# Start-up order of the Sync and Scalar queues: parameter loads moved to the ScalarE queue, and the initial semaphore charges issued after the first bulk loads

A Trainium2 kernel in raw Bass, reviewed for correctness before it was run.

## The reference

~~~python
import jax, jax.numpy as jnp
from jax import lax
import numpy as np
D_MODEL = 2048
BATCH = 1
SEQ = 256
DEPTH = 1
ATT_HEAD_DIM = 128
ATT_HEADS = D_MODEL // ATT_HEAD_DIM
ATT_KV_HEADS = ATT_HEADS // 4
ATT_GROUP = ATT_HEADS // ATT_KV_HEADS
WINDOW = 128
BLOCK = 128
ROPE_THETA = 10000.0
RWKV_HEAD_DIM = 64
RWKV_HEADS = D_MODEL // RWKV_HEAD_DIM
RWKV_DIM = RWKV_HEADS * RWKV_HEAD_DIM
DECAY_LORA = max(32, int(round(1.8 * D_MODEL ** 0.5 / 32)) * 32)
ICLR_LORA = max(32, int(round(1.8 * D_MODEL ** 0.5 / 32)) * 32)
GATE_LORA = max(32, int(round(0.6 * D_MODEL ** 0.8 / 32)) * 32)
D_FF = 4 * D_MODEL
NORM_EPS = 1e-6
GN_EPS = 64e-5
MASK_VALUE = -1e30
Q_COLS = ATT_HEADS * ATT_HEAD_DIM
KV_COLS = ATT_KV_HEADS * ATT_HEAD_DIM
SHIFT_SIZES = [RWKV_DIM, RWKV_DIM, RWKV_DIM, DECAY_LORA, DECAY_LORA, ICLR_LORA, ICLR_LORA, GATE_LORA]
SHIFT_COLS = sum(SHIFT_SIZES)
IN_SIZES = [Q_COLS, KV_COLS, KV_COLS, SHIFT_COLS, D_MODEL, D_MODEL]
IN_COLS = sum(IN_SIZES)
kernel_name = 'hybrid_swa_rwkv7_sandwich_block'
def _split(t, sizes):
    idx = [int(i) for i in np.cumsum(sizes)[:-1]]
    return jnp.split(t, idx, axis=-1)
def rms_norm(x, gain):
    x32 = x.astype(jnp.float32)
    y = x32 * lax.rsqrt(jnp.mean(x32 * x32, axis=-1, keepdims=True) + NORM_EPS)
    return (y * gain.astype(jnp.float32)).astype(x.dtype)
def rope_tables(T):
    pos = jnp.arange(T, dtype=jnp.float32)
    inv_freq = ROPE_THETA ** (-jnp.arange(0, ATT_HEAD_DIM, 2, dtype=jnp.float32) / ATT_HEAD_DIM)
    ang = pos[:, None] * inv_freq[None, :]
    return jnp.cos(ang), jnp.sin(ang)
def apply_rope(x, cos, sin):
    x1, x2 = jnp.split(x.astype(jnp.float32), 2, axis=-1)
    return jnp.concatenate([x1 * cos - x2 * sin, x2 * cos + x1 * sin], axis=-1).astype(x.dtype)
def banded_gqa_attention(q, k, v, sink):
    B, T = q.shape[0], q.shape[1]
    nb = T // BLOCK
    qb = q.reshape(B, nb, BLOCK, ATT_KV_HEADS, ATT_GROUP, ATT_HEAD_DIM)
    def windows(t):
        tp = jnp.pad(t, ((0, 0), (BLOCK, BLOCK), (0, 0), (0, 0)))
        tp = tp.reshape(B, nb + 2, BLOCK, ATT_KV_HEADS, ATT_HEAD_DIM)
        return jnp.concatenate([tp[:, :-2], tp[:, 1:-1], tp[:, 2:]], axis=2)
    kw, vw = windows(k), windows(v)
    scale = ATT_HEAD_DIM ** -0.5
    s = jnp.einsum('bnqkgd,bnskd->bnkgqs', qb, kw, preferred_element_type=jnp.float32) * scale
    qi = jnp.arange(BLOCK)[:, None]
    sj = jnp.arange(3 * BLOCK)[None, :]
    in_window = jnp.abs(sj - BLOCK - qi) <= WINDOW
    kpos = jnp.arange(nb)[:, None] * BLOCK - BLOCK + jnp.arange(3 * BLOCK)[None, :]
    in_range = (kpos >= 0) & (kpos < T)
    valid = in_window[None, :, :] & in_range[:, None, :]
    s = jnp.where(valid[None, :, None, None], s, MASK_VALUE)
    sink_col = jnp.broadcast_to(
        sink.astype(jnp.float32).reshape(ATT_KV_HEADS, ATT_GROUP)[None, None, :, :, None, None],
        s.shape[:-1] + (1,))
    p = jax.nn.softmax(jnp.concatenate([s, sink_col], axis=-1), axis=-1)[..., :-1]
    o = jnp.einsum('bnkgqs,bnskd->bnqkgd', p.astype(vw.dtype), vw, preferred_element_type=jnp.float32)
    return o.reshape(B, T, ATT_HEADS * ATT_HEAD_DIM)
def centred_token_shift(c, mu):
    prev = jnp.pad(c[:, :-1], ((0, 0), (1, 0), (0, 0)))
    nxt = jnp.pad(c[:, 1:], ((0, 0), (0, 1), (0, 0)))
    return c + mu * (0.5 * (prev + nxt) - c)
def wkv7_scan(r, decay, k, v, a_vec, b_vec, reverse):
    B = r.shape[0]
    xs = tuple(jnp.moveaxis(t, 1, 0) for t in (r, decay, k, v, a_vec, b_vec))
    S0 = jnp.zeros((B, RWKV_HEADS, RWKV_HEAD_DIM, RWKV_HEAD_DIM), jnp.float32)
    def step(S, inp):
        r_t, w_t, k_t, v_t, a_t, b_t = inp
        sa = jnp.einsum('bhij,bhj->bhi', S, a_t)
        S = S * w_t[:, :, None, :] + sa[..., None] * b_t[:, :, None, :] + v_t[..., None] * k_t[:, :, None, :]
        y = jnp.einsum('bhij,bhj->bhi', S, r_t)
        return S, y
    _, ys = lax.scan(step, S0, xs, reverse=reverse)
    return jnp.moveaxis(ys, 0, 1)
def rwkv7_direction(r, k, v, kk, wd, ad, w0, w_up, a0, a_up, k_a, reverse):
    B, T = r.shape[0], r.shape[1]
    heads = lambda t: t.reshape(B, T, RWKV_HEADS, RWKV_HEAD_DIM)
    w_log = -jax.nn.softplus(-(w0.astype(jnp.float32) + jnp.tanh(wd) @ w_up.astype(jnp.float32))) - 0.5
    decay = jnp.exp(-jnp.exp(w_log))
    a = jax.nn.sigmoid(a0.astype(jnp.float32) + ad @ a_up.astype(jnp.float32))
    k_mod = k * (1.0 + (a - 1.0) * k_a.astype(jnp.float32))
    y = wkv7_scan(heads(r), heads(decay), heads(k_mod), heads(v), -kk, kk * heads(a), reverse)
    return y, k_mod
def rwkv7_bidirectional(cols, mu, w0_fwd, w_up_fwd, w0_bwd, w_up_bwd, a0_fwd, a_up_fwd,
                        a0_bwd, a_up_bwd, g_up, k_k, k_a, r_k, ln_x_gain, ln_x_bias):
    c = centred_token_shift(cols.astype(jnp.float32), mu.astype(jnp.float32))
    r, k, v, wd_f, wd_b, ad_f, ad_b, gd = _split(c, SHIFT_SIZES)
    B, T = r.shape[0], r.shape[1]
    heads = lambda t: t.reshape(B, T, RWKV_HEADS, RWKV_HEAD_DIM)
    kk = heads(k * k_k.astype(jnp.float32))
    kk = kk / jnp.maximum(jnp.sqrt(jnp.sum(kk * kk, axis=-1, keepdims=True)), 1e-12)
    y_f, k_f = rwkv7_direction(r, k, v, kk, wd_f, ad_f, w0_fwd, w_up_fwd, a0_fwd, a_up_fwd, k_a, False)
    y_b, k_b = rwkv7_direction(r, k, v, kk, wd_b, ad_b, w0_bwd, w_up_bwd, a0_bwd, a_up_bwd, k_a, True)
    y = y_f + y_b
    mean = jnp.mean(y, axis=-1, keepdims=True)
    var = jnp.mean(jnp.square(y - mean), axis=-1, keepdims=True)
    y = ((y - mean) * lax.rsqrt(var + GN_EPS)).reshape(B, T, RWKV_DIM)
    y = y * ln_x_gain.astype(jnp.float32) + ln_x_bias.astype(jnp.float32)
    k_bonus = heads(0.5 * (k_f + k_b))
    r_k_h = r_k.astype(jnp.float32).reshape(RWKV_HEADS, RWKV_HEAD_DIM)
    bonus = jnp.sum(heads(r) * k_bonus * r_k_h, axis=-1, keepdims=True) * heads(v)
    g = jax.nn.sigmoid(gd) @ g_up.astype(jnp.float32)
    return (y + bonus.reshape(B, T, RWKV_DIM)) * g
def setup_inputs(seed: int = 0) -> dict:
    key = jax.random.key(seed)
    ks = jax.random.split(key, 26)
    f32 = jnp.float32
    nrm = lambda k, shape, scale: scale * jax.random.normal(k, shape, f32)
    gain = lambda k: 1.0 + 0.05 * jax.random.normal(k, (DEPTH, D_MODEL), f32)
    return {
        'x': jax.random.normal(ks[0], (BATCH, SEQ, D_MODEL), f32),
        'norm_pre_mix': gain(ks[1]),
        'w_in': nrm(ks[2], (DEPTH, D_MODEL, IN_COLS), D_MODEL ** -0.5),
        'mu_shift': jax.random.uniform(ks[3], (DEPTH, SHIFT_COLS), f32),
        'attn_sink': nrm(ks[4], (DEPTH, ATT_HEADS), 0.5),
        'w0_fwd': jax.random.uniform(ks[5], (DEPTH, RWKV_DIM), f32, -4.0, 0.5),
        'w_up_fwd': nrm(ks[6], (DEPTH, DECAY_LORA, RWKV_DIM), 0.1),
        'w0_bwd': jax.random.uniform(ks[7], (DEPTH, RWKV_DIM), f32, -4.0, 0.5),
        'w_up_bwd': nrm(ks[8], (DEPTH, DECAY_LORA, RWKV_DIM), 0.1),
        'a0_fwd': nrm(ks[9], (DEPTH, RWKV_DIM), 0.1),
        'a_up_fwd': nrm(ks[10], (DEPTH, ICLR_LORA, RWKV_DIM), 0.1),
        'a0_bwd': nrm(ks[11], (DEPTH, RWKV_DIM), 0.1),
        'a_up_bwd': nrm(ks[12], (DEPTH, ICLR_LORA, RWKV_DIM), 0.1),
        'g_up': nrm(ks[13], (DEPTH, GATE_LORA, RWKV_DIM), GATE_LORA ** -0.5),
        'k_k': 0.85 + nrm(ks[14], (DEPTH, RWKV_DIM), 0.05),
        'k_a': 1.0 + nrm(ks[15], (DEPTH, RWKV_DIM), 0.05),
        'r_k': nrm(ks[16], (DEPTH, RWKV_DIM), 0.1),
        'ln_x_gain': gain(ks[17]),
        'ln_x_bias': nrm(ks[18], (DEPTH, RWKV_DIM), 0.01),
        'w_out': nrm(ks[19], (DEPTH, D_MODEL, D_MODEL), D_MODEL ** -0.5),
        'norm_post_mix': gain(ks[20]),
        'norm_pre_ffn': gain(ks[21]),
        'w_ffn_up': nrm(ks[22], (DEPTH, D_MODEL, D_FF), D_MODEL ** -0.5),
        'w_ffn_down': nrm(ks[23], (DEPTH, D_FF, D_MODEL), D_FF ** -0.5),
        'norm_post_ffn': gain(ks[24]),
    }
def reference(x, norm_pre_mix, w_in, mu_shift, attn_sink, w0_fwd, w_up_fwd, w0_bwd, w_up_bwd,
              a0_fwd, a_up_fwd, a0_bwd, a_up_bwd, g_up, k_k, k_a, r_k, ln_x_gain, ln_x_bias,
              w_out, norm_post_mix, norm_pre_ffn, w_ffn_up, w_ffn_down, norm_post_ffn):
    B, T, _ = x.shape
    cos, sin = rope_tables(T)
    h = x
    for l in range(DEPTH):
        xn = rms_norm(h, norm_pre_mix[l])
        cols = xn @ w_in[l]
        q, k, v, rw_cols, gate_attn, gate_rwkv = _split(cols, IN_SIZES)
        q = apply_rope(q.reshape(B, T, ATT_KV_HEADS, ATT_GROUP, ATT_HEAD_DIM),
                       cos[None, :, None, None, :], sin[None, :, None, None, :])
        k = apply_rope(k.reshape(B, T, ATT_KV_HEADS, ATT_HEAD_DIM),
                       cos[None, :, None, :], sin[None, :, None, :])
        v = v.reshape(B, T, ATT_KV_HEADS, ATT_HEAD_DIM)
        o_attn = banded_gqa_attention(q, k, v, attn_sink[l])
        o_rwkv = rwkv7_bidirectional(rw_cols, mu_shift[l], w0_fwd[l], w_up_fwd[l], w0_bwd[l],
                                     w_up_bwd[l], a0_fwd[l], a_up_fwd[l], a0_bwd[l], a_up_bwd[l],
                                     g_up[l], k_k[l], k_a[l], r_k[l], ln_x_gain[l], ln_x_bias[l])
        merged = (jax.nn.sigmoid(gate_attn.astype(jnp.float32)) * o_attn
                  + jax.nn.sigmoid(gate_rwkv.astype(jnp.float32)) * o_rwkv)
        mix = merged.astype(x.dtype) @ w_out[l]
        h = h + rms_norm(mix, norm_post_mix[l])
        hn = rms_norm(h, norm_pre_ffn[l])
        ff = jnp.square(jax.nn.relu(hn @ w_ffn_up[l])) @ w_ffn_down[l]
        h = h + rms_norm(ff, norm_post_ffn[l])
    return h
_drawn_inputs = setup_inputs
def setup_inputs(seed=0):
    import zlib
    import numpy as np
    out = dict(_drawn_inputs(seed))
    spreads = {}
    factors = {'attn_sink': 8.0, 'a0_fwd': 2.713, 'a0_bwd': 2.847, 'k_k': 3.049, 'ln_x_bias': 8.0}
    for name, (base, spread) in spreads.items():
        noise = np.random.default_rng([zlib.crc32(name.encode()), seed]).standard_normal(out[name].shape)
        drawn = base * np.exp(spread * noise) if base else spread * noise
        out[name] = __import__('jax').numpy.asarray(drawn.astype(out[name].dtype))
    for name, factor in factors.items():
        out[name] = (out[name] * factor).astype(out[name].dtype)
    return out
~~~

## The kernel before

This version passed the check below.

Parts that the change does not touch are left out, as marked.

~~~python
from contextlib import ExitStack
import numpy as np
import concourse.bass as bass
from concourse import mybir
D = 2048
T = 256
P = 128
KT = D // P
HD = 128
KVH = 4
GRP = 4
PAIRS = D // P
DL = 96
GL = 256
FF = 4 * D
EPS = 1e-6
GN_EPS = 64e-5
DECAY_E = float(np.exp(-0.5))
P0SCALE = 2.0 ** 56
LV = 7
Q0, K0, V0 = 0, D, D + 512
SH0 = D + 1024
R0, RK0, RV0 = SH0, SH0 + D, SH0 + 2 * D
LO0 = SH0 + 3 * D
GA0 = LO0 + 4 * DL + GL
GR0 = GA0 + D
C_ID, C_GM, C_CENT, C_HALF, C_SEL = 0, 128, 640, 768, 896
C_SM = C_SEL + 2
C_END = C_SM + P
CA_COS, CA_SIN, CA_MASK, CA_END = 0, 256, 512, 1024
PARAMS_A = ["mu_shift", "w0_fwd", "w0_bwd", "a0_fwd", "a0_bwd"]
PARAMS_B = ["k_k", "k_a", "r_k", "ln_x_gain", "ln_x_bias", "norm_pre_mix", "norm_pre_ffn"]
# ... lines 33 to 73 left out
        a[:, CA_MASK + qb * T:CA_MASK + (qb + 1) * T] = np.where(np.abs(j - q) <= 128, 0.0, -1e30)
    return c, a, lm
def block_kernel(nc, I, cst_d, csa_d, lm_d, out_d):
    f32, f32r, i32 = mybir.dt.float32, mybir.dt.float32r, mybir.dt.int32
    ACT, ALU, AX = mybir.ActivationFunctionType, mybir.AluOpType, mybir.AxisListType
    w_in, w_out, w_up, w_dn = I["w_in"][0], I["w_out"][0], I["w_ffn_up"][0], I["w_ffn_down"][0]
    ctx = ExitStack()
    with ctx:
        nbuf = [0]
        def sb(name, shape, dt=f32, stack=ctx):
            return stack.enter_context(nc.sbuf_tensor(name, shape, dt))
        def sig(name, per=1):
            return Sig(ctx.enter_context(nc.semaphore(name)), per)
        raw = sb("raw", [P, 4, 2048])
        whi = sb("whi", [P, 2, 2048], f32r)
        wlo = sb("wlo", [P, 2, 2048], f32r)
        xT = sb("xT", [P, KT, 2, T], f32r)
        cst = sb("cst", [P, C_END])
        lmk = sb("lmk", [P, LV, 2, P], mybir.dt.float16)
        pA = sb("pA", [P, 112])
        pB = sb("pB", [P, 112])
        small = sb("small", [P, 64])
        cells = sb("cells", [P, 8])
        epsh = sb("epsh", [P, 4])
        diag = sb("diag", [P, 2, P])
        ident = cst[:, C_ID:C_ID + P]
        centred, ones_half, hsel = cst[:, C_CENT:C_CENT + P], cst[:, C_HALF:C_HALF + P], cst[:, C_SEL:C_SEL + 2]
        PB = [ctx.enter_context(nc.psum_tensor(f"bank{b}", [P, 512], f32)) for b in range(8)]
        mixers = ExitStack()
        mrg = sb("mrg", [P, KT, T], stack=mixers)
        lact = sb("lact", [P, 4, T], stack=mixers)
        gact = sb("gact", [P, 2, T], stack=mixers)
        muL = sb("muL", [P, 6], stack=mixers)
        raw4 = sb("raw4", [P, 4, T + 2], stack=mixers)
        zero = sb("zero", [P, P], stack=mixers)
        der = sb("der", [P, 112], stack=mixers)
        Pd = [sb(f"Pd{d}", [P, 2, P + 1], stack=mixers) for d in range(2)]
        att = ExitStack()
        xtok = sb("xtok", [P, 2, D], stack=att)
        csa = sb("csa", [P, CA_END], stack=att)
        prow = sb("prow", [P, 3, P], stack=att)
        tokA = sb("tokA", [P, 2, T], stack=att)
        tokB = sb("tokB", [P, 2, T], stack=att)
        kr = sb("kr", [P, T], stack=att)
        qr = sb("qr", [P, 2, T], stack=att)
        vf = sb("vf", [P, T], stack=att)
        vtok = sb("vtok", [P, 2, HD], stack=att)
        scm = sb("scm", [P, 2, T], stack=att)
        prb = sb("prb", [P, 2, 2, T], stack=att)
        prT = sb("prT", [P, 2, T], stack=att)
        sinkb = sb("sinkb", [P, 16], stack=att)
        sm = sb("sm", [P, 16], stack=att)
        att.close()
        rw = ExitStack()
        G = sb("G", [P, 4, 2, 4, P], stack=rw)
        CT = [sb(f"CT{c}", [P, 2, P], f32r, stack=rw) for c in range(2)]
        W = [sb(f"W{c}", [P, 2, P], f32r, stack=rw) for c in range(2)]
        TS = [sb(f"TS{c}", [P, 2, P], f32r, stack=rw) for c in range(2)]
        Dm = sb("Dm", [P, 2, 4, P], f32r, stack=rw)
        DT = sb("DT", [P, 2, 4, P], f32r, stack=rw)
        def gram_of(d, q, a):
            return G[:, a, 1 - d, q, :]
        def inverse_of(d, q):
            return DT[:, 1 - d, q, :]
        def woven(t, l, q, n):
            m = 1 << l
            whole = t[:, 0, q, :]
            return bass.AP(whole.tensor, whole.offset, [list(whole.ap[0]), [2 * m, n * P // (2 * m)], [4 * P + m, 2], [1, m]])
        def in_blocks(flat, l):
            return flat.rearrange("p (n two m) -> p n two m", two=2, m=1 << l)
        sh = sb("sh", [P, 3, T], stack=rw)
        nb = sb("nb", [P, 3, T], stack=rw)
        gt = sb("gt", [P, T], stack=rw)
        gup = sb("gup", [P, T], stack=rw)
        upw = sb("upw", [P, 4, P], stack=rw)
        upg = sb("upg", [P, 2, P], stack=rw)
        AR = [sb(f"AR{d}", [P, 2, T], stack=rw) for d in range(2)]
        kh = [sb(f"kh{d}", [P, T], stack=rw) for d in range(2)]
        ta = [sb(f"ta{d}", [P, T], stack=rw) for d in range(2)]
        dec = [sb(f"dec{d}", [P, T], stack=rw) for d in range(2)]
        tw = dec
        km = kh
        bh = ta
        kk = sb("kk", [P, T], stack=rw)
        sq = nb[:, 0, :]
        kA = sb("kA", [P, T], stack=rw)
        kB = sb("kB", [P, T], stack=rw)
        rk = sb("rk", [P, T], stack=rw)
        rep = sb("rep", [P, 2, P], stack=rw)
        Vt = sb("Vt", [P, 2, P], stack=rw)
        KB = sb("KB", [P, 4, P], stack=rw)
        rhs = sb("rhs", [P, 4, 64], f32r, stack=rw)
        U = sb("U", [P, 2, 4, 64], stack=rw)
        Sm = sb("Sm", [P, 2, P], stack=rw)
        st = sb("st", [P, 8], stack=rw)
        ysb = sb("ysb", [P, T], stack=rw)
        yc = sb("yc", [P, T], stack=rw)
        ysq = sb("ysq", [P, T], stack=rw)
        bon = sb("bon", [P, T], stack=rw)
        AS = sb("AS", [P, 2, 2, P], stack=rw)
        pl = sb("pl", [P, 2], stack=rw)
        rw.close()
        mixers.close()
        ffn = ExitStack()
        acc = sb("acc", [P, 2, D], stack=ffn)
        hres = sb("hres", [P, 2, D], stack=ffn)
        gain = sb("gain", [P, D], stack=ffn)
        sb("ahead_of_ft", [P, 72], stack=ffn)
        ft = sb("ft", [P, 8, 2, T], f32r, stack=ffn)
        fa = sb("fa", [P, 2, T], stack=ffn)
        fs = sb("fs", [P, 2, T], stack=ffn)
        junk = sb("junk", [P, 8, 512], stack=ffn)
        fin = sb("fin", [P, 2, 512], stack=ffn)
        ffn.close()
        raw_full = [sig(f"raw_full{s}") for s in range(4)]
        w_hi, w_lo, w_used, d_evac = sig("w_hi"), sig("w_lo"), sig("w_used"), sig("d_evac")
        s = {}
        for name, per in dict(
            ld_x=1, ld_c=1, ld_c2=1, ld_p=1, n_sq=8, n_st=2, n_pow=1, x_n=2, x_tp=1, x_hi=1, x_lo=1, prm_ms=1,
            prm_tp=1, prm_ev=1, exp_ms=1,
            k_r1=1, k_r=1, v_tp=1, v_tok=1, q_r1=4, q_r=4, sc=4, sc_m=4, mx=4, mx2=4, neg=4,
            ex=4, esink=4, den=4, rden=4, prn=4, p_tp=4, p_T=4, pv=4, o_ev=4,
            ga_m=4, lo_nb=1, lo_df=1, lo_sh=1, lo_act=1, lo_fin=1, drv=1, zr=1, d_cp=4,
            up_ld=1, sh_nb=1, sh_df=1, shifted=1, gate_t=1, sqd=1, ss=1, ssm=1, rs=1, rrep=1, rbc=1, nkk=1, gg=2,
            kAB=1, rkd=1, lw=1, la=1, lg=1, tws=1, decs=2, tas=1, gups=1, scan=2, inv=2, ar=2, tt=2, bhs=2, km1=2, km2=2,
            khs=2, kbs=1, t2=1, vtp=1, vts=1, gram=4, gmask=8, dt0=2, d0p=2, d0=2, ctm=12, wmm=12, wev=12,
            ddm=10, dtm=12, tse=10, dup=10, dtup=12, kbtp=1, kbs2=1, rhsm=2, rhsc=2, um=2, ue=2, resm=2, rese=2, dum=2, due=2,
            smm=1, sme=1, ym=1, ye=1, ysqs=1, var=1, vars=1, vpow=1, vrep=1, vbc=1, bonm=1, bonv=1, asc=1, plc=1,
            y1=1, y2=1, y3=1, y4=1, y5=1,
            mg_hi=1, mg_lo=1, mg_last=1, x_free=1, part=1, p_ev=1, p_add=1, o_pl=1, o_cp=1, ld_h=1, ld_g=1, m_h=1,
            h_n=2, h_tp=1, h_hi=1, h_lo=1, up_re=8, up_ad=8, up_sq=8, up_hi=8, up_lo=8, dn_acc=4, f_g=1, f_last=1, f_o=1, ld_g2=1, done=1,
        ).items():
            s[name] = sig(name, per)
        CHARGED = [w_lo, d_evac] + [s[n] for n in (
            "k_r1", "q_r1", "k_r", "q_r", "v_tp", "sc", "sc_m", "esink", "p_tp", "p_T", "o_ev", "ga_m", "lg", "y5", "due", "dum", "gg", "vars",
            "ye", "rese", "y1", "ym", "y3", "sme", "asc", "kbtp", "gate_t", "shifted", "up_sq", "up_ad", "dn_acc", "o_cp")]
        for x in CHARGED:
            x.base = 1
        U_ATT, U_GA, U_RW0, U_LO, U_RW = 0, 24, 40, 44, 46
        U_OUT = U_RW + 4 * PAIRS
        U_FF = U_OUT + 16
        EARLY = 2
        STEPS = ((2, 2), (2, 2), (2, 3), (3, 2), (3, 2), (1, 2))
        FCH = 8
        IDLE = 40
        def pair_unit(j, n):
            if isinstance(n, int) and n == 0:
                return U_RW0 + j, U_RW0 + j
            return U_RW + j, 4 * n + U_RW + j
        def raw_count(u_static):
            if u_static < U_GA:
                return 16 * (u_static // 3 + 1)
            return 16 * ((u_static - U_GA) // 4 + 1) + (16 * U_GA // 3 if u_static % 4 < 3 else 0)
        OUT = [(n, kc) for n in range(4) for kc in range(3)] + [(n, 3) for n in range(4)]
        def out_banks(n, kc):
            if n == 1 and kc == 3:
                return [PB[2], PB[7]]
            first = 0 if n < 2 else 2 * n - 1
            return PB[first:first + 2]
        def kept(b, n):
            return acc[:, b, 512 * n:512 * n + 512]
        block = ctx.enter_context(nc.Block())
        @block.sync
        def _(sp):
            def load(u_static, u_count, src, n=P, style="B"):
                slot = u_static % 4
                first_gates = isinstance(u_count, int) and u_count < U_GA + 4
                sp.wait_ge(w_lo.sem, w_lo.n(u_count - (2 if first_gates else 3)))
                if style == "B":
                    dst = raw[:, slot, :].rearrange("p (k c) -> p k c", k=KT)[:, :, 0:n]
                else:
                    dst = raw[:, slot, :].rearrange("p (k c) -> p k c", k=4)
                sp.dma_start(dst, src).then_inc(raw_full[slot].sem, 16)
            def cols(c, n=P):
                return w_in[:, bass.ds(c, n)].rearrange("(k p) c -> p k c", p=P)
            for x in CHARGED:
                sp.sem_inc(x.sem, 1)
            for b in range(2):
                sp.dma_start(xtok[:, b, :], I["x"][0][P * b:P * b + P, :]).then_inc(s["ld_x"].sem, 16)
            sp.dma_start(cst[:], cst_d).then_inc(s["ld_c"].sem, 16)
            row = 0
            sp.wait_ge(s["prm_ms"].sem, s["prm_ms"].n(1))
            mu = I["mu_shift"][0]
            n_prm = 0
            for slot, names in ((0, PARAMS_A), (1, PARAMS_B)):
                row = 0
                for name in names:
                    v = mu[0:3 * D] if name == "mu_shift" else I[name][0]
                    n = v.shape[0] // P
                    sp.dma_start(prow[row:row + n, slot, :], v.rearrange("(t c) -> t c", c=P)).then_inc(s["ld_p"].sem, 16)
                    n_prm += 1
                    row += n
            sp.dma_start(prow[0:4, 2, 0:DL], mu[3 * D:3 * D + 4 * DL].rearrange("(t c) -> t c", c=DL)).then_inc(s["ld_p"].sem, 16)
            sp.dma_start(prow[4:6, 2, :], mu[3 * D + 4 * DL:].rearrange("(t c) -> t c", c=P)).then_inc(s["ld_p"].sem, 16)
            sp.dma_start(sinkb[:], I["attn_sink"].partition_broadcast(P)[:, 0, :]).then_inc(s["ld_p"].sem, 16)
            for j in range(3):
                c = (K0, V0, Q0)[j]
                sp.dma_start(raw[:, j, :].rearrange("p (k c) -> p k c", k=KT), w_in[:, c:c + P].rearrange("(k p) c -> p k c", p=P))\
                    .then_inc(raw_full[j].sem, 16)
            sp.dma_start(csa[:], csa_d).then_inc(s["ld_c2"].sem, 16)
            sp.dma_start(lmk[:], lm_d).then_inc(s["ld_c2"].sem, 16)
            def attention_load(j, g, u, slot):
                c = (K0 + P * g, V0 + P * g)[j] if j < 2 else Q0 + P * (j - 2) + 4 * P * g
                sp.wait_ge(w_lo.sem, w_lo.n(u - 2))
                sp.dma_start(raw[:, slot, :].rearrange("p (k c) -> p k c", k=KT), cols(c)).then_inc(raw_full[slot].sem, 16)
            with sp.Fori(0, KVH - 1, 1) as i:
                for j in (3, 4, 5):
                    attention_load(j, i, 6 * i + j, j % 3)
                for j in (0, 1, 2):
                    attention_load(j, i + 1, 6 * i + 6 + j, j % 3)
            for j in (3, 4, 5):
                attention_load(j, KVH - 1, 6 * (KVH - 1) + j, j % 3)
            for j in range(4):
                load(U_GA + j, U_GA + j, cols(GA0 + P * j))
            with sp.Fori(0, 3, 1) as i:
                for j in range(4):
                    load(U_GA + j, 4 * i + 4 + U_GA + j, cols(GA0 + P * j + 4 * P + 4 * P * i))
            for j, c0 in enumerate((RK0, R0, RV0, GR0)):
                load(U_RW0 + j, U_RW0 + j, cols(c0))
            lora = [(LO0 + DL * j, DL) for j in range(4)] + [(LO0 + 4 * DL + P * j, P) for j in range(2)]
            for j, (c, n) in enumerate(lora):
                load(U_LO + j, U_LO + j, w_in[:, c:c + n].rearrange("(k p) c -> p k c", p=P), n)
            def pair_units(i):
                for j, c0 in enumerate((RK0, R0, RV0, GR0)):
                    load(U_RW + j, 4 * i + U_RW + j, cols(c0 + P * i))
            def pair_ups(i):
                if not isinstance(i, int) or i > 0:
                    sp.wait_ge(s["lg"].sem, s["lg"].before(i))
                for j, name in enumerate(("w_up_fwd", "w_up_bwd", "a_up_fwd", "a_up_bwd")):
                    sp.dma_start(upw[0:DL, j, :], I[name][0][:, bass.ds(P * i, P)]).then_inc(s["up_ld"].sem, 16)
                sp.dma_start(upg[:], I["g_up"][0][:, bass.ds(P * i, P)].rearrange("(k p) c -> p k c", p=P)).then_inc(s["up_ld"].sem, 16)
            sp.wait_ge(s["ga_m"].sem, s["ga_m"].n(16))
            sp.wait_ge(s["o_ev"].sem, s["o_ev"].n(16))
            pair_ups(0)
            pair_units(1)
            with sp.Fori(0, PAIRS - 2, 1) as i:
                pair_units(i + 2)
                pair_ups(i + 1)
            pair_ups(PAIRS - 1)
            for j, (n, kc) in enumerate(OUT):
                load(U_OUT + j, U_OUT + j, w_out[kc * 512:(kc + 1) * 512, 512 * n:512 * n + 512].rearrange("(k p) c -> p k c", p=P), style="A")
            with sp.Fori(0, FCH, 1) as i:
                for j in range(8):
                    load(U_FF + j, 16 * i + U_FF + j, w_up[:, bass.ds(P * j + 1024 * i, P)].rearrange("(k p) c -> p k c", p=P))
                for j in range(8):
                    nblk, kc = j // 2, j % 2
                    load(U_FF + 8 + j, 16 * i + U_FF + 8 + j,
                         w_dn[bass.ds(512 * kc + 1024 * i, 512), 512 * nblk:512 * nblk + 512].rearrange("(k p) c -> p k c", p=P), style="A")
            sp.wait_ge(s["m_h"].sem, s["m_h"].n(8))
            sp.dma_start(gain[:], I["norm_post_ffn"].partition_broadcast(P)[:, 0, :]).then_inc(s["ld_g2"].sem, 16)
            for b in range(2):
                for half in range(2):
                    sp.wait_ge(s["f_o"].sem, s["f_o"].n(2 * b + half + 1))
                    hs = slice(1024 * half, 1024 * half + 1024)
                    sp.dma_start(out_d[0][b * P:(b + 1) * P, hs], acc[:, b, hs]).then_inc(s["done"].sem, 16)
            sp.wait_ge(s["done"].sem, s["done"].n(64))
        @block.scalar
        def _(act):
            A = nc.scalar
            def cut_hi(u_static, u, half=None):
                if half == 1:
                    A.activation(whi[:, u_static % 2, 1024:], raw[:, u_static % 4, 1024:], ACT.Copy).then_inc(w_hi.sem, 1)
                    return
                slot = u_static % 4
                step = u - u_static
                act.wait_ge(raw_full[slot].sem, raw_full[slot].n(raw_count(u_static) + step * 4))
                if u_static >= 2:
                    act.wait_ge(w_used.sem, w_used.n(u - 1))
                if half is None:
                    A.activation(whi[:, u_static % 2, :], raw[:, slot, :], ACT.Copy).then_inc(w_hi.sem, 2)
                else:
                    A.activation(whi[:, u_static % 2, 0:1024], raw[:, slot, 0:1024], ACT.Copy).then_inc(w_hi.sem, 1)
            squares_out = mrg[:].rearrange("p k t -> p (k t)")
            act.wait_ge(s["ld_x"].sem, s["ld_x"].n(32))
            for b in range(2):
                for q in range(4):
                    c = 4 * b + q
                    A.activation(squares_out[:, 512 * c:512 * c + 512], xtok[:, b, 512 * q:512 * q + 512], ACT.Square,
                                 accum_out=small[:, c:c + 1]).then_inc(s["n_sq"].sem, 1)
            def hi_parts(turned, hi, banks, col, k0=0, k1=KT):
                for k in range(k0, k1):
                    act.wait_ge(s[turned].sem, k // 2 + 1)
                    A.activation(xT[:, k, 0, :], banks[(k // 2) % 4][:, T * (k % 2):T * (k % 2) + T], ACT.Copy,
                                 scale=pB[:, col + k:col + k + 1]).then_inc(s[hi].sem, 1)
            def cut_attention(u_static, i=0):
                slot = u_static % 3 if u_static < U_GA else u_static % 4
                act.wait_ge(raw_full[slot].sem, raw_full[slot].n(raw_count(u_static) + 32 * i))
                if u_static >= 2:
                    act.wait_ge(w_used.sem, w_used.n(u_static + 6 * i - 1))
                A.activation(whi[:, u_static % 2, :], raw[:, slot, :], ACT.Copy).then_inc(w_hi.sem, 2)
            def evacuate(j, g, u_static, u):
                act.wait_ge(w_used.sem, w_used.n(u + 1))
                bank = PB[u_static % 2]
                if j == 1:
                    act.wait_ge(s["v_tp"].sem, s["v_tp"].before(g))
                    A.activation(vf[:], bank[:, 0:T], ACT.Copy).then_inc(d_evac.sem, 1)
                    return
                if j == 0:
                    act.wait_ge(s["q_r1"].sem, s["q_r1"].before(g))
                else:
                    act.wait_ge(s["k_r1"].sem, s["k_r1"].at(g))
                    act.wait_ge(s["q_r1"].sem, s["q_r1"].at(g, j - 2))
                A.activation(tokA[:, 0, :], bank[:, 0:T], ACT.Copy)
                A.activation(tokA[0:64, 1, :], bank[64:P, 0:T], ACT.Copy)
                A.activation(tokA[64:P, 1, :], bank[0:64, 0:T], ACT.Copy).then_inc(d_evac.sem, 1)
            def gate_tanh(j, i):
                u = U_GA + j
                act.wait_ge(w_used.sem, w_used.n(4 * i + u + 1))
                act.wait_ge(s["ga_m"].sem, s["ga_m"].at(i, j))
                A.activation(tokA[:, j % 2, :], PB[u % 2][:, 0:T], ACT.Tanh, scale=0.5).then_inc(d_evac.sem, 1)
            def turned(g, h):
                act.wait_ge(s["p_tp"].sem, s["p_tp"].at(g, h + 1))
                A.activation(prT[:].rearrange("p a b -> p (a b)"), PB[5][:, :], ACT.Copy).then_inc(s["p_T"].sem, 1)
            def output(g, h):
                act.wait_ge(s["pv"].sem, s["pv"].at(g, h + 1))
                A.activation(mrg[:, bass.ds(4 * g + h, 1), :].rearrange("p a t -> p (a t)"), PB[6][:, 0:T], ACT.Copy)\
                    .then_inc(s["o_ev"].sem, 1)
            def exponentials(g, h):
                act.wait_ge(s["neg"].sem, s["neg"].at(g, h + 1))
                act.wait_ge(s["p_tp"].sem, s["p_tp"].at(g, h - 1) if h >= 2 else s["p_tp"].before(g))
                for qb in range(2):
                    x = A.activation(prb[:, h % 2, qb, :], scm[:, qb, :], ACT.Exp, bias=sm[:, 6 + qb:7 + qb],
                                     scale=float(HD) ** -0.5, accum_out=sm[:, 8 + qb:9 + qb])
                x.then_inc(s["ex"].sem, 1)
                A.activation(sm[:, 10:12], sm[:, 4:6], ACT.Exp).then_inc(s["esink"].sem, 1)
            def step(j, g, hg, u_static, i=0):
                u = u_static + 6 * i
                if g is None:
                    gate_tanh(j, 0)
                else:
                    evacuate(j, g, u_static, u)
                h = (j + 1) % 6
                if hg is not None and h < 4:
                    output(hg, h)
                h = (j + 2) % 6
                if hg is not None and h < 4:
                    turned(hg, h)
                if j == 2 and g is not None:
                    act.wait_ge(s["v_tp"].sem, s["v_tp"].at(g))
                    A.activation(vtok[:].rearrange("p a b -> p (a b)"), PB[2][:, 0:T], ACT.Copy).then_inc(s["v_tok"].sem, 1)
                cut_attention(u_static + 2, i)
                h = (j + 3) % 6
                if hg is not None and h < 4:
                    exponentials(hg, h)
            cut_attention(0)
            act.wait_ge(s["prm_ev"].sem, s["prm_ev"].n(3))
            hi_parts("x_tp", "x_hi", PB[2:6], 80, 0, 8)
            cut_attention(1)
            hi_parts("x_tp", "x_hi", PB[2:6], 80, 8, KT)
            for j in (0, 1, 2):
                step(j, 0, None, j)
            with act.Fori(0, KVH - 1, 1) as i:
                for j in (3, 4, 5):
                    step(j, i, i, j, i)
                for j in (0, 1, 2):
                    step(j, i + 1, i, 6 + j, i)
            for j in (3, 4, 5):
                step(j, KVH - 1, KVH - 1, 18 + j)
            for j in (0, 1, 2):
                step(j, None, KVH - 1, U_GA + j)
            gate_tanh(3, 0)
            cut_hi(U_GA + 5, U_GA + 5)
            with act.Fori(0, 3, 1) as i:
                for j in range(4):
                    gate_tanh(j, i + 1)
                    cut_hi(U_GA + j + 2, 4 * i + 4 + U_GA + j + 2)
            act.wait_ge(s["zr"].sem, s["zr"].n(7))
            act.wait_ge(s["drv"].sem, s["drv"].n(6))
            def dense(j, i):
                if isinstance(i, int) and i >= PAIRS:
                    return
                u_static, u = pair_unit(j, i)
                act.wait_ge(w_used.sem, w_used.n(u + 1))
                if j < 3:
                    act.wait_ge(s["shifted"].sem, s["shifted"].before(i))
                else:
                    act.wait_ge(s["gate_t"].sem, s["gate_t"].before(i))
                slot = (1, 0, 2, 3)[j]
                A.activation(raw4[:, slot, 1:T + 1], PB[u_static % 2][:, 0:T], ACT.Copy).then_inc(s["d_cp"].sem, 1)
            def cut_pair(j, i, half=None):
                if i is not None:
                    u_static, u = pair_unit(j, i)
                    cut_hi(u_static + 2, u + 2, half)
            def decays(n):
                act.wait_ge(s["kbtp"].sem, s["kbtp"].before(n))
                act.wait_ge(s["lw"].sem, s["lw"].at(n))
                for d in range(2):
                    x = A.activation(tw[d][:], PB[2][:, T * d:T * d + T], ACT.Tanh, scale=0.5,
                                     bias=der[:, bass.ds(16 * d + n, 1)])
                x.then_inc(s["tws"].sem, 1)
            def decays_exp(n):
                act.wait_ge(s["tws"].sem, s["tws"].at(n))
                for d in range(2):
                    A.activation(dec[d][:], tw[d][:], ACT.Exp, scale=-0.5 * DECAY_E, bias=-0.5 * DECAY_E).then_inc(s["decs"].sem, 1)
            def rates(n):
                act.wait_ge(s["la"].sem, s["la"].at(n))
                for d in range(2):
                    x = A.activation(ta[d][:], PB[3][:, T * d:T * d + T], ACT.Tanh, scale=0.5,
                                     bias=der[:, bass.ds(32 + 16 * d + n, 1)])
                x.then_inc(s["tas"].sem, 1)
            def low_rank(j):
                u = U_LO + j
                n = DL if j < 4 else P
                act.wait_ge(w_used.sem, w_used.n(u + 1))
                if j == 0:
                    act.wait_ge(s["shifted"].sem, s["shifted"].n(1))
                    act.wait_ge(d_evac.sem, d_evac.n(U_LO))
                else:
                    act.wait_ge(s["lo_sh"].sem, s["lo_sh"].n(j))
                A.activation(raw4[0:n, 0, 1:T + 1], PB[u % 2][0:n, 0:T], ACT.Copy).then_inc(d_evac.sem, 1)
                cut_hi(u + 2, u + 2)
                if j == 4:
                    rates(0)
                act.wait_ge(s["lo_sh"].sem, s["lo_sh"].n(j + 1))
                if j < 2:
                    A.activation(lact[0:n, j, :], lact[0:n, j, :], ACT.Tanh).then_inc(s["lo_act"].sem, 1)
                elif j >= 4:
                    A.activation(gact[:, j - 4, :], gact[:, j - 4, :], ACT.Tanh, scale=0.5).then_inc(s["lo_act"].sem, 1)
            def squares(n):
                act.wait_ge(s["shifted"].sem, s["shifted"].at(n))
                A.activation(sq, sh[:, 1, :], ACT.Square, scale=pB[:, bass.ds(n, 1)]).then_inc(s["sqd"].sem, 1)
            def key_parts(n):
                A.activation(kA[:], sh[:, 1, :], ACT.Copy, scale=der[:, bass.ds(64 + n, 1)])
                A.activation(kB[:], sh[:, 1, :], ACT.Copy, scale=der[:, bass.ds(80 + n, 1)]).then_inc(s["kAB"].sem, 1)
                A.activation(rk[:], sh[:, 0, :], ACT.Copy, scale=pB[:, bass.ds(32 + n, 1)]).then_inc(s["rkd"].sem, 1)
            def values(n):
                act.wait_ge(s["ym"].sem, s["ym"].before(n))
                act.wait_ge(s["vtp"].sem, s["vtp"].at(n))
                A.activation(Vt[:].rearrange("p a b -> p (a b)"), PB[2][:, T:2 * T], ACT.Copy).then_inc(s["vts"].sem, 1)
            def gate_up(n):
                act.wait_ge(s["gg"].sem, s["gg"].before(n))
                act.wait_ge(s["lg"].sem, s["lg"].at(n))
                A.activation(gup[:], PB[2][:, 0:T], ACT.Copy).then_inc(s["gups"].sem, 1)
            def plain(n, d):
                act.wait_ge(s["d0p"].sem, s["d0p"].at(n, d + 1))
                A.activation(Dm[:, :, 2 * d:2 * d + 2, :], PB[4 - d][:, :].rearrange("p (d h c) -> p d h c", d=2, h=2), ACT.Copy)\
                    .then_inc(s["d0"].sem, 1)
            def merged_hi(k0, k1, part_of=None):
                x = A.activation(xT[:, k0:k1, 0, :], mrg[:, k0:k1, :], ACT.Copy)
                if part_of is None:
                    x.then_inc(s["mg_hi"].sem, 1)
            def keep_part(n, b):
                act.wait_ge(s["mg_lo"].sem, s["mg_lo"].n(3))
                if b == 0:
                    act.wait_ge(s["part"].sem, s["part"].n(n + 1))
                else:
                    act.wait_ge(w_used.sem, w_used.n(U_OUT + 3 * n + 3))
                A.activation(kept(b, n), PB[b][:, :], ACT.Copy).then_inc(s["p_ev"].sem, 1)
# ... lines 522 to 624 left out
            merged_hi(15, 16)
            act.dma_start(gain[:], I["norm_post_mix"].partition_broadcast(P)[:, 0, :]).then_inc(s["ld_g"].sem, 16)
            act.dma_start(hres[:], I["x"][0].rearrange("(b p) c -> p b c", p=P)).then_inc(s["ld_h"].sem, 16)
            cut_hi(U_OUT + 9, U_OUT + 9)
# ... lines 629 to 658 left out
            def cut_first(u_static, u):
                slot = u_static % 4
                act.wait_ge(raw_full[slot].sem, raw_full[slot].n(raw_count(u_static) + (u - u_static) * 4))
                act.wait_ge(w_used.sem, w_used.n(u - 1))
                A.activation(whi[:, u_static % 2, 0:1024], raw[:, slot, 0:1024], ACT.Copy).then_inc(w_hi.sem, 1)
            def chunk(i, last):
                for j in range(16):
# ... lines 666 to 689 left out
        def _(dve):
            V = nc.vector
# ... lines 692 to 698 left out
            def rstd(col, norm, eps=EPS):
# ... lines 700 to 703 left out
                V.tensor_scalar(small[:, col + 10:col + 12], small[:, col + 8:col + 10], 1.0 / D, eps, ALU.mult, ALU.add)\
                    .then_inc(s["n_st"].sem, 1)
            V.memset(prow[:], 0.0).then_inc(s["prm_ms"].sem, 1)
            V.memset(epsh[:], -0.5).then_inc(s["exp_ms"].sem, 1)
            rstd(0, 0)
# ... lines 709 to 753 left out
            def maxima(g, h):
# ... lines 755 to 759 left out
                dve.wait_ge(s["mx"].sem, s["mx"].at(g, h + 1))
                sink = sinkb[:, bass.ds(4 * g + h, 1)]
                V.tensor_scalar(sm[:, 2:4], sm[:, 0:2], float(HD) ** -0.5, sink, ALU.mult, ALU.max).then_inc(s["mx2"].sem, 1)
                dve.wait_ge(s["mx2"].sem, s["mx2"].at(g, h + 1))
# ... lines 764 to 775 left out
            def cut_attention(u_static, i=0):
                slot = u_static % 3 if u_static < U_GA else u_static % 4
                dve.wait_ge(w_hi.sem, w_hi.n(2 * (u_static + 6 * i) + 2))
                V.tensor_tensor(wlo[:, u_static % 2, :], raw[:, slot, :], whi[:, u_static % 2, :].bitcast(f32), ALU.subtract)\
                    .then_inc(w_lo.sem, 1)
            def step(j, g, hg, u_static, i=0):
# ... lines 782 to 813 left out
            def low_rank(j):
                u = U_LO + j
                n = DL if j < 4 else P
                dst = lact[0:n, j, :] if j < 4 else gact[:, j - 4, :]
                dve.wait_ge(d_evac.sem, d_evac.n(u + 1))
# ... lines 819 to 828 left out
            def dense(j, i):
# ... lines 830 to 832 left out
                dve.wait_ge(s["d_cp"].sem, s["d_cp"].at(i, j + 1))
                row = raw4[:, (1, 0, 2, 3)[j], 1:T + 1]
                V.tensor_tensor(row, row, PB[u_static % 2][:, T:2 * T], ALU.add).then_inc(d_evac.sem, 1)
            blocks = lambda t: t.rearrange("p (a b) -> p a b", a=2)
            r, k, v = sh[:, 0, :], sh[:, 1, :], sh[:, 2, :]
# ... lines 838 to 1285 left out
        def _(pe):
            M = nc.tensor.matmul
# ... lines 1288 to 1323 left out
            pe.wait_ge(s["ld_c"].sem, s["ld_c"].n(16))
            pe.wait_ge(s["ld_p"].sem, s["ld_p"].n(16 * (len(PARAMS_A) + len(PARAMS_B) + 3)))
            for q in range(3):
                nc.tensor.transpose(PB[7][:, P * q:P * q + P], prow[:, q, :], ident).then_inc(s["prm_tp"].sem, 1)
            def token_tiles(src, banks, ready, free, done, u_static, u, unit):
                products = lambda k2: (pe.wait_ge(s[free].sem, 2 * k2 + 2), unit(u_static, u, 2 * k2, 2 * k2 + 2))
# ... lines 1330 to 1453 left out
            class Prep:
# ... lines 1455 to 1457 left out
                def lora_w(self):
                    n = self.n
                    pe.wait_ge(s["up_ld"].sem, s["up_ld"].n(16 * 5 * n + 80))
                    for q in range(2):
                        x = M(PB[2][:, T * q:T * q + T], upw[0:DL, q, :], lact[0:DL, q, :], start=True, stop=True)
                    inc(x, "lw")
                def lora_a(self):
                    for q in range(2):
                        x = M(PB[3][:, T * q:T * q + T], upw[0:DL, 2 + q, :], lact[0:DL, 2 + q, :], start=True, stop=True)
                    inc(x, "la")
                def squares(self):
# ... lines 1469 to 1743 left out
INS = ["x", "norm_pre_mix", "w_in", "mu_shift", "attn_sink", "w0_fwd", "w_up_fwd", "w0_bwd", "w_up_bwd", "a0_fwd", "a_up_fwd",
       "a0_bwd", "a_up_bwd", "g_up", "k_k", "k_a", "r_k", "ln_x_gain", "ln_x_bias", "w_out", "norm_post_mix", "norm_pre_ffn",
       "w_ffn_up", "w_ffn_down", "norm_post_ffn"]
def kernel(**inputs):
# ... lines 1748 to 1754 left out
    for name, arr in [(n, _np.ascontiguousarray(inputs[n])) for n in INS] + [("constants", c), ("attn_constants", a), ("level_masks", lm)]:
        arrays[f"in_{name}"] = arr
        aps[name] = nc.dram_tensor(f"in_{name}", arr.shape, _mybir.dt.from_np(arr.dtype), kind="ExternalInput").ap()
    out = nc.dram_tensor("out", (1, T, D), _mybir.dt.float32, kind="ExternalOutput").ap()
# ... lines 1759 to 1762 left out
~~~

## The change

The change shortens the kernel's prologue. The fifteen small parameter loads (`prow`, `sinkb`) leave the Sync queue, where they waited for the `prow` memset ahead of the first weight tiles, and go out from ScalarE, which waits for `prm_ms` itself. Sync now issues the token, constant, first three weight and mask loads at once. It then adds the one-off +1 to each `CHARGED` semaphore, just before the first loads that have to wait.

~~~diff
--- before.py
+++ after.py
@@ -245,34 +245,19 @@
                     dst = raw[:, slot, :].rearrange("p (k c) -> p k c", k=4)
                 sp.dma_start(dst, src).then_inc(raw_full[slot].sem, 16)
             def cols(c, n=P):
                 return w_in[:, bass.ds(c, n)].rearrange("(k p) c -> p k c", p=P)
-            for x in CHARGED:
-                sp.sem_inc(x.sem, 1)
             for b in range(2):
                 sp.dma_start(xtok[:, b, :], I["x"][0][P * b:P * b + P, :]).then_inc(s["ld_x"].sem, 16)
             sp.dma_start(cst[:], cst_d).then_inc(s["ld_c"].sem, 16)
-            row = 0
-            sp.wait_ge(s["prm_ms"].sem, s["prm_ms"].n(1))
-            mu = I["mu_shift"][0]
-            n_prm = 0
-            for slot, names in ((0, PARAMS_A), (1, PARAMS_B)):
-                row = 0
-                for name in names:
-                    v = mu[0:3 * D] if name == "mu_shift" else I[name][0]
-                    n = v.shape[0] // P
-                    sp.dma_start(prow[row:row + n, slot, :], v.rearrange("(t c) -> t c", c=P)).then_inc(s["ld_p"].sem, 16)
-                    n_prm += 1
-                    row += n
-            sp.dma_start(prow[0:4, 2, 0:DL], mu[3 * D:3 * D + 4 * DL].rearrange("(t c) -> t c", c=DL)).then_inc(s["ld_p"].sem, 16)
-            sp.dma_start(prow[4:6, 2, :], mu[3 * D + 4 * DL:].rearrange("(t c) -> t c", c=P)).then_inc(s["ld_p"].sem, 16)
-            sp.dma_start(sinkb[:], I["attn_sink"].partition_broadcast(P)[:, 0, :]).then_inc(s["ld_p"].sem, 16)
             for j in range(3):
                 c = (K0, V0, Q0)[j]
                 sp.dma_start(raw[:, j, :].rearrange("p (k c) -> p k c", k=KT), w_in[:, c:c + P].rearrange("(k p) c -> p k c", p=P))\
                     .then_inc(raw_full[j].sem, 16)
             sp.dma_start(csa[:], csa_d).then_inc(s["ld_c2"].sem, 16)
             sp.dma_start(lmk[:], lm_d).then_inc(s["ld_c2"].sem, 16)
+            for x in CHARGED:
+                sp.sem_inc(x.sem, 1)
             def attention_load(j, g, u, slot):
                 c = (K0 + P * g, V0 + P * g)[j] if j < 2 else Q0 + P * (j - 2) + 4 * P * g
                 sp.wait_ge(w_lo.sem, w_lo.n(u - 2))
                 sp.dma_start(raw[:, slot, :].rearrange("p (k c) -> p k c", k=KT), cols(c)).then_inc(raw_full[slot].sem, 16)
@@ -342,8 +327,20 @@
                 if half is None:
                     A.activation(whi[:, u_static % 2, :], raw[:, slot, :], ACT.Copy).then_inc(w_hi.sem, 2)
                 else:
                     A.activation(whi[:, u_static % 2, 0:1024], raw[:, slot, 0:1024], ACT.Copy).then_inc(w_hi.sem, 1)
+            act.wait_ge(s["prm_ms"].sem, s["prm_ms"].n(1))
+            mu = I["mu_shift"][0]
+            for slot, names in ((0, PARAMS_A), (1, PARAMS_B)):
+                row = 0
+                for name in names:
+                    v = mu[0:3 * D] if name == "mu_shift" else I[name][0]
+                    n = v.shape[0] // P
+                    act.dma_start(prow[row:row + n, slot, :], v.rearrange("(t c) -> t c", c=P)).then_inc(s["ld_p"].sem, 16)
+                    row += n
+            act.dma_start(prow[0:4, 2, 0:DL], mu[3 * D:3 * D + 4 * DL].rearrange("(t c) -> t c", c=DL)).then_inc(s["ld_p"].sem, 16)
+            act.dma_start(prow[4:6, 2, :], mu[3 * D + 4 * DL:].rearrange("(t c) -> t c", c=P)).then_inc(s["ld_p"].sem, 16)
+            act.dma_start(sinkb[:], I["attn_sink"].partition_broadcast(P)[:, 0, :]).then_inc(s["ld_p"].sem, 16)
             squares_out = mrg[:].rearrange("p k t -> p (k t)")
             act.wait_ge(s["ld_x"].sem, s["ld_x"].n(32))
             for b in range(2):
                 for q in range(4):
~~~

## The check

The check is the build for the chip, then a run in the instruction-level simulator with its race detector on. The run must end, and the outputs must be finite and agree with the reference within bounds. The ways it can end:

A. it passes
B. a data race: two accesses to the same memory (SBUF, PSUM or DRAM) that nothing orders, a PSUM bank conflict among them
C. a semaphore race: a wait that different increments can meet, or an increment or clear that is not ordered with a wait and can change what the wait sees
D. deadlock or hang: instructions wait on each other for ever, whether the build finds the cycle, the simulator stops, or the run times out
E. NaN or inf turns up in an output or on the way
F. wrong values: finite, but they differ from the reference by more than the check allows
G. a read of memory that was never written or still holds another tile's data, or an access out of bounds
H. the build refuses the kernel: no space, an operand or instruction that the hardware rules do not allow, or a check of the builder such as low-precision accumulation
I. the chip stops the program with an error

## The review, before the run

**Parameter loads on ScalarE.**
- DVE memsets `prow` as its first instruction and increments `prm_ms`. ScalarE runs `act.wait_ge(s["prm_ms"].sem, ...)` before the first write, so memset and DMA are ordered. DVE waits for nothing there, so no cycle arises.
- `ld_p` gets 5 + 7 + 3 = 15 increments of 16. PE waits for `16 * (len(PARAMS_A) + len(PARAMS_B) + 3)` = 240, the full sum, so completion order does not matter.
- `sinkb` has no earlier writer, and its load counts in `ld_p`.
- Shapes and row offsets are unchanged. `n_prm` is unused elsewhere in the Sync body, and `mu` is defined again in the ScalarE body.
- These are plain copies, and ScalarE already issues DMAs later (`gain`, `hres`), so the queue is legal.

**Sync loads.** `xtok`, `cst`, `raw[:, 0..2]`, `csa` and `lmk` are first writes. Their completion counts (`ld_x` 32, `raw_full` 16) are unchanged.

**Charges.** Every `CHARGED` semaphore has `base = 1`, and Sync's `sem_inc` supplies that unit. Previously the charges came before every Sync DMA. Anything depending on `ld_x`, `ld_c` or `raw_full` was therefore ordered after all of them. Now the first eight DMAs precede the charges, so that ordering is gone and each semaphore needs another.

- `d_evac`: ScalarE's first increment follows `act.wait_ge(s["q_r1"].sem, s["q_r1"].before(g))` with g = 0, a wait for 1. Only Sync can meet it at that point. Sync charges `w_lo`, `d_evac`, `k_r1`, `q_r1` in that order, so `d_evac` is safe.
- `v_tp`: ScalarE waits for `before(0)` before producing `vf`. PE's increment follows that, so it is safe.
- `p_tp` is safe the same way, through `exponentials`. `sc`, `p_T`, `o_ev` and `esink` look like the same ring pattern, though part of their code is not shown.
- Everything that depends on unit 3 or later is ordered after all charges, because `attention_load` follows them in Sync's program.

**`w_lo` is the exception.** DVE's first increment is `cut_lo(0, 0)`, which waits only on `w_hi`. ScalarE raises `w_hi` after `raw_full[0]`, whose DMA now precedes the charge. The visible prelude of ScalarE, DVE and PE holds no wait on a charged semaphore before this. DVE's +1 is therefore unordered with Sync's +1.

Unit 1 is in the same state. ScalarE's `cut_attention(1)` skips the `w_used` wait because `u_static < 2`. It needs only `x_tp` up to 4, which four transpose banks can supply before any product. Unit 2 is ordered, since its cut on ScalarE follows `evacuate(0, ...)`.

PE must wait for `w_lo.n(1)` = 2 before using `wlo` of unit 0. The value 2 can come from {Sync charge, DVE unit 0} or from {DVE unit 0, DVE unit 1}. One wait can be met by different increments, and the charge is not ordered with it.

The data would still be right, since DVE unit 0 is in both sets and a late charge only delays a wait. In practice Sync's charges land microseconds before DVE's first cut. A detector working on happens-before rather than observed time should still report it. Sync's own wait for 2 is sound, because its charge is earlier in its own program.

**Numerics and space.** Neither changes.

**Least trust:** `for x in CHARGED: sp.sem_inc(x.sem, 1)` after the `raw_full` loads, for `w_lo`. What could save it is a charged wait in the unseen PE or DVE prelude, or a detector that tolerates two unordered sources when the count stays harmless.

Chances: A 39%, B 4%, C 50%, D 3%, E 0.5%, F 1%, G 1%, H 1%, I 0.5%.

Forecast: C

## The result

The version failed with a semaphore race.

~~~text
SemaphoreRace: DVE (I-1915) increments semaphore 105:w_lo from 2 to 3 and is not ordered after PE (I-4096)'s wait for it >= 2, which can be met by SP (I-60) (incremented it to 1) and also by this update: on hardware the wait may pass after either.
~~~

## The repair

A later version passed the same check. Against the failing version:

~~~diff
--- before.py
+++ after.py
@@ -243,26 +243,26 @@
                     dst = raw[:, slot, :].rearrange("p (k c) -> p k c", k=KT)[:, :, 0:n]
                 else:
                     dst = raw[:, slot, :].rearrange("p (k c) -> p k c", k=4)
                 sp.dma_start(dst, src).then_inc(raw_full[slot].sem, 16)
             def cols(c, n=P):
                 return w_in[:, bass.ds(c, n)].rearrange("(k p) c -> p k c", p=P)
             for b in range(2):
                 sp.dma_start(xtok[:, b, :], I["x"][0][P * b:P * b + P, :]).then_inc(s["ld_x"].sem, 16)
             sp.dma_start(cst[:], cst_d).then_inc(s["ld_c"].sem, 16)
+            for x in CHARGED:
+                sp.sem_inc(x.sem, 1)
             for j in range(3):
                 c = (K0, V0, Q0)[j]
                 sp.dma_start(raw[:, j, :].rearrange("p (k c) -> p k c", k=KT), w_in[:, c:c + P].rearrange("(k p) c -> p k c", p=P))\
                     .then_inc(raw_full[j].sem, 16)
             sp.dma_start(csa[:], csa_d).then_inc(s["ld_c2"].sem, 16)
             sp.dma_start(lmk[:], lm_d).then_inc(s["ld_c2"].sem, 16)
-            for x in CHARGED:
-                sp.sem_inc(x.sem, 1)
             def attention_load(j, g, u, slot):
                 c = (K0 + P * g, V0 + P * g)[j] if j < 2 else Q0 + P * (j - 2) + 4 * P * g
                 sp.wait_ge(w_lo.sem, w_lo.n(u - 2))
                 sp.dma_start(raw[:, slot, :].rearrange("p (k c) -> p k c", k=KT), cols(c)).then_inc(raw_full[slot].sem, 16)
             with sp.Fori(0, KVH - 1, 1) as i:
                 for j in (3, 4, 5):
                     attention_load(j, i, 6 * i + j, j % 3)
                 for j in (0, 1, 2):
                     attention_load(j, i + 1, 6 * i + 6 + j, j % 3)
~~~

## Which parts matter

Each of these was run through the same check:

- only the part of the repair at lines 252 to 252 (from `for j in range(3):`) of the failing version: failed with a data race ("RaceCondition: Single-core race (core 0) / WRITE(raw) without proper synchronization with prior op WRITE(raw) that updates raw_full0 to 16, but this WRITE only waited on raw_full0 >= 0. Both are SDMA packets (numbered per (queue, engine) ring, over the whole run, in the order their producers registered them): prior is packets on HWDGE queue of SP (qSPDynamicHW) engines 0,1,2,3,4,5,6,7,8,9,10,11,12,13,14,15 (#3 on engine 0); current is packets on HWDGE queue of SP (qSPDynamicHW) engines 0,1,2,3,4,5,6,7,8,9,10,11,12,13,14,15 (#8 on engine 0): same ring (en")
- only the part of the repair at lines 258 to 259 (from `for x in CHARGED:`) of the failing version: deadlocked ("DeadlockException: Deadlock detected! / simulate(): machine quiescent with 44 timeline(s) still parked — deadlock: /   core 0 I-1896: parked on SemWait { wait: SyncWait { sync_type: semaphore, id: 107, ant_name: Some("d_evac"), wait_mode: sem_ge_imm, wait_value: Some(2), wait_reg: None }, receive_overhead_ns: 11 }")

## Why

**The fault.** The change moves `for x in CHARGED:` / `sp.sem_inc(x.sem, 1)` below the three initial `raw_full[j]` loads on Sync. `w_lo` is in `CHARGED` and has base 1, so its wait for the first cut is a wait for 2: one unit from Sync's charge and one from DVE.

Before the change, Sync's charge preceded the load of `raw[:, 0, :]` in Sync's program. That load raises `raw_full[0]`. ScalarE waits for it in `cut_attention(0)` and raises `w_hi`. DVE waits for `w_hi` and then increments `w_lo`. The charge therefore came ahead of every `w_lo` increment by DVE, through a chain of waits.

After the change the chain starts at a DMA issued before the charge. Nothing visible makes DVE's first cut wait for it.

**The message, counted.** In the simulated run Sync's I-60 took `w_lo` to 1. The next increment took it to 2; by the visible code that is DVE's cut of unit 0. DVE's I-1915 then took it from 2 to 3, the cut of unit 1. PE's I-4096 waits for 2.

Unit 1's cut need not follow that wait. ScalarE's `cut_attention(1)` skips `w_used` because `u_static >= 2` is false, and the `hi_parts` call before it needs `x_tp` only up to 4.

With the charge unordered, 2 can be {charge, unit 0} or {unit 0, unit 1}. The message says exactly this: the wait "can be met by SP (I-60)" and "also by this update".

**The repair.** It puts the charge loop after the `cst` load and before the three `raw` loads, and deletes the later loop. The charge again precedes `raw_full[0]`, so it precedes both DVE increments. The order is fixed as charge, unit 0, unit 1, and 2 always means that unit 0 is cut. Unit 1's cut is still not tied to PE's wait and need not be. This restores a real ordering, so it is a cure.

**The two parts.** Each fails alone.
- Only adding the early loop charges every semaphore twice. Sync's first `attention_load` (u = 3) waits for `w_lo.n(1)`, that is 2, and the two charges meet it. The load then overwrites slot 0 without waiting for the earlier load. The reported numbers fit: counting Sync's DMAs from zero, the first `raw` load is #3 and the first `attention_load` is #8.
- Only deleting the late loop leaves no charge at all. In `evacuate(0, ...)`, ScalarE's wait on `q_r1` stands before its first `d_evac` increment, and, as far as the printed code shows, only the charge could meet that wait. An instruction that needs `d_evac` at 2 is thus parked for ever. The message does not name its engine.

**Unrelated lines.** The parameter loads moved to ScalarE stay in the passing version, as does the removal of the `prm_ms` wait from Sync. Neither has to do with the fault. Nor did the charges have to precede the `xtok` and `cst` loads, since the repaired version passes with them after.

**Not settled.** The tool printed one report, so it is open whether any other charged semaphore would also have been reported in the failing version. PE's wait and part of DVE's prelude are in lines left out, so the link from I-4096 to unit 0's product rests on the counts.

## On a chip

By the visible code this particular race would hardly do harm on a chip: DVE's cut of unit 0 belongs to both sets that can make 2, so a late charge could only make PE start later, and Sync's own waits follow its charge in program order. This rests on the code, with PE's use of `wlo` left out; no chip run is shown.

## The review in hindsight

The review was right in cause, semaphore and letter. The deciding step was to look for a new ordering for each charged semaphore once the charges no longer preceded the first loads, and to find that `w_lo` had none. It then wrote: "The value 2 can come from {Sync charge, DVE unit 0} or from {DVE unit 0, DVE unit 1}." That is the tool's message, with PE as the waiter and unit 1's cut as the second source.

It also checked why unit 1 can run ahead (no `w_used` wait, `x_tp` only up to 4), without which there would be no second source.

One small flaw is the remark that "Sync's charges land microseconds before DVE's first cut". No line or run gives that interval; the message shows only that in the simulated run the charge came first. The conclusion did not lean on it.

## What to carry to other kernels

When a semaphore starts with a one-off increment from one engine and is then counted up by another, check whether a chain of waits orders the start increment before the other engine's first increment; if none does, check whether a later increment can stand in for it in a wait, as unit 1's cut does here. Program order on the first engine puts the start increment ahead of what that engine issues after it, not ahead of what it issued before. When moving such increments, list for each semaphore the first increment by its regular producer and trace back what triggers it; a trigger issued ahead of the charge, as the `raw` load of slot 0 is here, does not order the charge first. Move the charge rather than copy or drop it: here a second charge let a load write its slot without waiting for the load before it, and no charge deadlocked.
